# A change to a kernel

A Trainium2 kernel in raw Bass. Each change is traced through the code before it is run; then its result is given, and at the end why.

## The inputs

From the reference program:

~~~python
D_MODEL = 1024
BATCH = 1
SEQ = 512
DEPTH = 1
CHUNK = 64
N_META = 16
Q_BLOCK = 128
EPS = 1e-6
NEG_INF = -1e30
ROPE_BASE = 10000.0
FOX_HEADS = 8
FOX_HEAD_DIM = D_MODEL // (2 * FOX_HEADS)
FOX_WIDTH = FOX_HEADS * FOX_HEAD_DIM
MLA_HEADS = 8
MLA_NOPE_DIM = 64
MLA_ROPE_DIM = 32
MLA_V_DIM = D_MODEL // (2 * MLA_HEADS)
MLA_Q_RANK = D_MODEL // 4
MLA_KV_RANK = D_MODEL // 8
MLA_QK_DIM = MLA_NOPE_DIM + MLA_ROPE_DIM
MLA_WIDTH = MLA_HEADS * MLA_V_DIM
D_MIX = FOX_WIDTH + MLA_WIDTH
IN_SPLITS = (FOX_WIDTH, FOX_WIDTH, FOX_WIDTH, FOX_HEADS, FOX_WIDTH,
             MLA_Q_RANK, MLA_KV_RANK, MLA_ROPE_DIM, MLA_WIDTH)
D_IN = sum(IN_SPLITS)
CTX_LEN = 256
GRID_W = 64
D_MIX_2 = D_MODEL
HEAD_DIM = 64
ATT_HEADS = 8
ATT_KV_HEADS = 2
GQA_GROUP = ATT_HEADS // ATT_KV_HEADS
D_ATT = ATT_HEADS * HEAD_DIM
D_ATT_KV = ATT_KV_HEADS * HEAD_DIM
ATT_SCALE = HEAD_DIM ** -0.5
ROPE_THETA = 10000.0
ROPE_PAIRS = HEAD_DIM // 4
RWKV_HEADS = 8
RWKV_HEAD = 64
D_DECAY_LORA = 64
def setup_inputs(seed=0):
    out = dict(first_inputs(seed))
    for name, value in second_inputs(seed + 1).items():
        if name != "x":
            out[name + "_2"] = value
    return out
def setup_inputs(seed=0):
    import zlib
    import numpy as np
    out = dict(_drawn_inputs(seed))
    spreads = {}
    factors = {'q_norm': 4.3,
     'kv_norm': 2.828,
     'ctx_2': 4.161,
     'c_ctx_2': 3.316,
     'b_ada_2': 7.604,
     'q_gain_2': 8.0,
     'k_gain_2': 8.0,
     'decay_up_2': 8.0,
     'iclr_a0_2': 5.594,
     'iclr_up_2': 3.306,
     'k_k_2': 3.521,
     'k_a_2': 3.224,
     'lnx_g_2': 8.0,
     'lnx_b_2': 54.134,
     'ln1_b_2': 2.947,
     'ln2_b_2': 2.918}
    for name, (base, spread) in spreads.items():
        noise = np.random.default_rng([zlib.crc32(name.encode()), seed]).standard_normal(out[name].shape)
        drawn = base * np.exp(spread * noise) if base else spread * noise
        out[name] = __import__('jax').numpy.asarray(drawn.astype(out[name].dtype))
    for name, factor in factors.items():
        out[name] = (out[name] * factor).astype(out[name].dtype)
    return out
~~~

## The kernel

This version passes the check below. Parts that the changes do not touch are left out, as marked.

~~~python
from contextlib import ExitStack
import concourse.bass as bass
from concourse import mybir
F32 = mybir.dt.float32
ALU = mybir.AluOpType
ACT = mybir.ActivationFunctionType
AX = mybir.AxisListType.X
P = 128
D = 1024
KT = D // P
SEQ, META, CTX = 512, 16, 256
QT = SEQ // P
TOK2 = CTX + SEQ
H = 8
HD = 64
CH = 64
NOPE, ROPE, QK = 64, 32, 96
EXP, CAP = 16, 64
RING = 4
# ... lines 20 to 23 left out
FOX_SCALE, MLA_SCALE, GQA_SCALE = HD ** -0.5, QK ** -0.5, HD ** -0.5
# ... lines 25 to 28 left out
for _name, _w in (("ident", 128), ("causal", 128), ("chunkmask", 128), ("mcos", 80),
                  ("msin", 80), ("acos", 128), ("asin", 128), ("strict", 128), ("incl", 128),
                  ("pair0", 128), ("level", 128), ("levelT", 6 * 128), ("ident2", 64), ("seg", 512), ("headsum", 32),
                  ("headspread", 512), ("slot", 64), ("blockones", 128), ("groupsum", 2)):
# ... lines 33 to 35 left out
VEC = {}
_at = 0
for _name, _w in (("norm_pre", 8), ("q_norm", 2), ("kv_norm", 1), ("b_f", 1), ("cvec", 16), ("b_ada", 48),
                  ("mu", 14), ("w0", 8), ("a0", 8), ("k_k", 4), ("k_a", 4), ("r_k", 4), ("lnx_g", 4), ("lnx_b", 4)):
    VEC[_name] = (_at, _w)
    _at += _w
NVEC = _at
(LOAD, PROJ1, FOX, MLAPREP, MLA, OUT1, MOD, PROJ2, GQA, RWKV, RWPOST, OUT2, ROUTE, GATHER, EXPERTS,
 FINAL) = range(16)
N_SCAN = 25
LIVES = [
    ("const", NCONST, LOAD, FINAL), ("vec", NVEC, LOAD, FINAL), ("small", 512, LOAD, FINAL),
    ("xin", 5 * D, LOAD, LOAD), ("junk", D, LOAD, MOD), ("junk2", D, OUT2, FINAL),
# ... lines 49 to 62 stand in the diff
    ("gqT", 8 * 512, PROJ2, GQA), ("gkT", TOK2, PROJ2, GQA),
    ("raw", 2 * 772, PROJ2, PROJ2), ("nbr", 2 * 770, PROJ2, PROJ2),
    ("rT", 4 * SEQ, PROJ2, RWPOST), ("kT", 4 * TOK2, PROJ2, RWPOST), ("vT", 4 * TOK2, PROJ2, RWPOST),
    ("wal", TOK2, PROJ2, RWKV), ("gl", TOK2, PROJ2, RWPOST),
# ... lines 67 to 80 left out
def place():
    placed, at = [], {}
    for name, size, a, b in sorted(LIVES, key=lambda t: (-(t[3] - t[2]), -t[1])):
# ... lines 84 to 86 left out
                break
            off = max(off, o + s)
        placed.append((off, size, a, b))
        at[name] = (off, size)
# ... lines 91 to 112 stand in the diff
JOBS += [(PROJ2, "gq", _i, "a") for _i in range(4)]
JOBS += [(PROJ2, "gkv", _i, "a") for _i in range(6)]
JOBS += [(PROJ2, "rw", _i, "a") for _i in range(14)]
EXP_ORDER = []
for _e in range(EXP + 1):
    EXP_ORDER += [("gu", _e, 0)] * (_e < EXP) + [("down", _e - 1, 0)] * (_e > 0) + [("gu", _e, 1)] * (_e < EXP)
EXP_READS = [(k, 2 * e + n + 1 if k == "gu" else e + 1) for k, e, n in EXP_ORDER for _ in range(2)]
def unit_list(w):
    def cols(m, lo, n):
# ... lines 122 to 131 stand in the diff
    units += [cols(w["w_out_2"][0], lo, 512) for lo in (0, 512)]
    for kind, e, n in EXP_ORDER:
        if kind == "gu":
            units += [cols(w["exp_w_gate_2"][0, e], n * 512, 512), cols(w["exp_w_up_2"][0, e], n * 512, 512)]
# ... lines 136 to 150 left out
def emptied(n):
    return JOBS[n][3], sum(j[3] == JOBS[n][3] for j in JOBS[:n + 1])
def program(nc, w, out):
    at, top = place()
    with ExitStack() as ctx:
# ... lines 156 to 160 left out
        def sem(name):
            if name not in sems:
                sems[name] = ctx.enter_context(nc.semaphore(name))
            return sems[name]
        def stage(name):
            return sem(next(k for k, v in STAGES.items() if name in v))
        def after(name):
            return stage(name), next(v.index(name) + 1 for v in STAGES.values() if name in v)
        def T(name, lo=0, n=None, p=(0, P)):
            off, size = at[name]
            assert lo + (size - lo if n is None else n) <= size, name
            return arena[p[0]:p[1], off + lo:off + (size if n is None else lo + n)]
        def C(name, lo=0, n=None, p=(0, P)):
            off, size = CONST[name]
            return T("const", off + lo, size - lo if n is None else n, p)
# ... lines 176 to 178 left out
        def small(n):
            small_at[0] += n
            assert small_at[0] <= 512
            return T("small", small_at[0] - n, n)
        def bank(b, lo=0, n=BANK, p=(0, P)):
            return PS[p[0]:p[1], b * BANK + lo:b * BANK + lo + n]
        def bc(ap, n):
            return ap.unsqueeze(2).broadcast_to([ap.shape[0], ap.shape[1], n])
        def rep(ap, n):
            return ap.unsqueeze(1).broadcast_to([ap.shape[0], n, ap.shape[1]])
        def unit(i):
# ... lines 190 to 196 stand in the diff
        mss, mstd, mrs = small(10), small(10), small(10)
        omsc = small(32)
        wcs = (small(8), small(8))
# ... lines 200 to 205 stand in the diff
            e.drain()
            e.sem_inc(sem("phase_left"), 1)
            phase_n[e] = phase_n.get(e, 0) + 1
            e.wait_ge(sem("phase_left"), 4 * phase_n[e])
        def chain(e, name):
            n = [0]
            def link(ins):
                n[0] += 1
                ins.then_inc(sem(name), 1)
                e.wait_ge(sem(name), n[0])
                return ins
            return link
        def unit_wait(pe, i):
            pe.wait_ge(sem(f"unit_loaded{i % RING}"), 16 * (i // RING + 1))
        LAST_OF_UNIT = {U_UP: ("mq", 3), U_UP + 1: ("mk", 7), U_IN2: ("gq", 3), U_IN2 + 1: ("gkv", 5),
                        U_IN2 + 2: ("rw", 3), U_IN2 + 3: ("rw", 7), U_IN2 + 4: ("rw", 11), U_IN2 + 5: ("rw", 13)}
# ... lines 222 to 228 stand in the diff
            if U_OUT2 <= i < U_EXP:
                return sem("y2_done"), i - U_OUT2 + 1
            if i >= U_EXP:
                return (sem("gu_done"), EXP_READS[i - U_EXP][1]) if EXP_READS[i - U_EXP][0] == "gu" else \
                    (sem("down_done"), EXP_READS[i - U_EXP][1])
# ... lines 234 to 248 stand in the diff
                if mean:
                    act.wait_ge(sem("nmean_ready"), NMEANS[tag] + i + 1)
                link(act.activation(T(junk, 0, D, (0, n)), src, ACT.Square,
                                    bias=st_nmean[0:n, i:i + 1] if mean else 0.0,
                                    accum_out=st_ss[0:n, i:i + 1]))
            act.sem_inc(stage(f"{tag}_ss"), 1)
            k = len(srcs)
            act.wait_ge(*after(f"{tag}_var"))
            act.activation(st_std[:, 0:k], st_var[:, 0:k], ACT.Sqrt).then_inc(stage(f"{tag}_std"), 1)
# ... lines 258 to 261 left out
        def stats_dve(dve, link, tag, k, mean, eps):
            dve.wait_ge(*after(f"{tag}_ss"))
            dve.tensor_scalar(st_var[:, 0:k], st_ss[:, 0:k], 1.0 / D, eps, ALU.mult, ALU.add)\
                .then_inc(stage(f"{tag}_var"), 1)
            dve.wait_ge(*after(f"{tag}_std"))
# ... lines 267 to 271 left out
        fkT = T("fkT").rearrange("p (m t) -> p m t", t=528)
        fv = T("fv").rearrange("p (t n) -> p t n", n=512)
        mqT = T("mqT").rearrange("p (h t) -> p h t", t=SEQ)
        mkT = T("mkT").rearrange("p (h t) -> p h t", t=528)
        mv = T("mv").rearrange("p (t n) -> p t n", n=512)
        gqT = T("gqT").rearrange("p (j t) -> p j t", t=SEQ)
        gkv = T("gkv").rearrange("p (t n) -> p t n", n=256)
        mixR = T("mixR").rearrange("p (t n) -> p t n", n=D)
# ... lines 280 to 345 left out
        def att_act(act, kind, base, scale):
            for i in range(32 + 2):
                if i < 32:
# ... lines 349 to 353 left out
                    act.activation(prob[:, g % 2, 0:n], PS[:, (g % 2) * 1024:(g % 2) * 1024 + n], ACT.Exp,
                                   bias=nbias[:, i:i + 1], scale=scale, accum_out=rsum[:, i:i + 1])\
# ... lines 356 to 366 left out
        def att_dve(dve, link, kind, base, scale, dest, gate):
            for i in range(32 + 3):
# ... lines 369 to 382 left out
                if i >= 3 and (i - 3) % 8 == 7:
# ... lines 384 to 388 left out
                    src = bank(6 + (g // 8) % 2).rearrange("p (h n) -> p h n", n=64)
                    ins = dve.tensor_tensor(o, src, bc(rinv[:, qt * 8:qt * 8 + 8], 64), ALU.mult)
                    ins.then_inc(sem("heads_out"), 1)
                    if gate is not None:
                        dve.wait_ge(sem("heads_out"), g // 8 + 1)
                        link(dve.tensor_tensor(dest[:, qt, :], dest[:, qt, :], gate[:, qt, :], ALU.mult))
# ... lines 395 to 418 stand in the diff
            elif name == "ada":
                u = unit(FIRST_OF_UNIT[(name, i)])
                for k in range(2):
                    for gp in range(4):
                        mm = pe.matmul(bank(A, 0, 512, (32 * gp, 32 * gp + 32)), csil[:, 2 * gp + k, :],
                                       u[:, 2 * gp + k, :], start=(k == 0), stop=(k == 1))
# ... lines 425 to 432 stand in the diff
                    for k in range(2):
                        mm = pe.matmul(bank(b, 0, n), cqT[:, k, i * P:i * P + P], u[:, k, lo:lo + n],
                                       start=(k == 0), stop=(k == 1))
            elif name == "mv":
                u = unit(U_UP + 1)[:, 0, :].rearrange("p (h a n) -> p h a n", h=8, a=2)
# ... lines 438 to 451 left out
            else:
                u = unit(U_IN2 + 2 + i // 4)
                for b, t0, n in ((A, CTX, SEQ), (B, 0, CTX)):
                    if (i < 4 or i == 13) and b == B:
                        continue
                    for k in range(KT):
# ... lines 458 to 465 stand in the diff
                    continue
                if (name, i) in FIRST_OF_UNIT:
                    unit_wait(pe, FIRST_OF_UNIT[(name, i)])
                if n >= 4:
                    e, c = emptied(n - 4)
                    pe.wait_ge(sem("slot_dve" if e == "d" else "slot_act"), c)
                if before:
                    before(name, i)
                job_matmuls(pe, name, i, n % 4).then_inc(sem("job_done"), 1)
        fgate = T("fgate").rearrange("p (t n) -> p t n", n=512)
        mgate = T("mgate").rearrange("p (t n) -> p t n", n=512)
        qrow = T("qrow").rearrange("p (t n) -> p t n", n=768)
        gq = T("gq").rearrange("p (t n) -> p t n", n=512)
# ... lines 479 to 484 left out
        def job_empty(e, is_act, name, i, s):
            A, B = 2 * s, 2 * s + 1
            rows = META if i == 4 else P
            def copy(dst, src):
                return e.activation(dst, src, ACT.Copy) if is_act else e.tensor_copy(dst, src)
            if name == "fq":
                copy(fqT[0:64, 2 * i, :], bank(A, 0, 512, (0, 64)))
                return copy(fqT[0:64, 2 * i + 1, :], bank(A, 0, 512, (64, 128)))
# ... lines 493 to 515 stand in the diff
            if name == "mq":
                return copy(qrow[:, i, :], PS[:, A * BANK:A * BANK + 768])
            if name == "mv":
                return copy(mv[0:rows, i, :], bank(A, 0, 512, (0, rows)))
# ... lines 520 to 532 left out
        def jobs_empty(e, which, phase, after=None):
            for n, (ph, name, i, eng) in enumerate(JOBS):
                if ph != phase or eng != which:
                    continue
                e.wait_ge(sem("job_done"), n + 1)
                job_empty(e, which == "a", name, i, n % 4).then_inc(sem("slot_dve" if which == "d" else "slot_act"), 1)
                if name == "ada":
                    e.wait_ge(sem("slot_act"), emptied(n)[1])
                    e.sem_inc(sem("ada_rows"), 1)
                if name == "rw":
                    e.wait_ge(sem("slot_act"), emptied(n)[1])
                    e.sem_inc(sem("raw_ready"), 1)
                if after:
                    after(name, i)
        ident = C("ident")
        xin = T("xin").rearrange("p (t d) -> p t d", d=D)
# ... lines 549 to 551 left out
        mod = T("mod").rearrange("p (c v) -> p c v", v=2)
        ctxr = T("ctx").rearrange("p (t d) -> p t d", d=D)
        lnx = T("lnx").rearrange("p (t d) -> p t d", d=D)
# ... lines 555 to 594 left out
        def affine_norm(dve, link, tag, gb, ready=None):
            stats_dve(dve, link, tag, 4, True, LN_EPS)
            dve.wait_ge(sem(f"{gb}_loaded"), 16)
            for t in range(4):
# ... lines 599 to 601 left out
                ins = dve.tensor_tensor(x2[:, t, :], x2[:, t, :], T(gb, D, D), ALU.add)
# ... lines 603 to 610 left out
        def rwkv_pe(pe):
# ... lines 612 to 723 left out
            for j in range(4):
                if j >= 2:
                    pe.wait_ge(sem("rw_out"), j - 1)
                A = 3 * (j % 2)
# ... lines 728 to 788 left out
        def rwkv_dve(dve, link):
            kk_k = VEC["k_k"][0]
            for j in range(4):
                link(dve.tensor_scalar(kkT[:, j, :], kT[:, j, :], T("vec", kk_k + j, 1), None, ALU.mult))
                dve.tensor_tensor(kk_sq(j), kkT[:, j, :], kkT[:, j, :], ALU.mult).then_inc(sem("kksq_ready"), 1)
            def add_offsets(g):
                dve.wait_ge(sem("lora_done"), g + 1)
                for d in range(2):
                    dve.tensor_tensor(by("sg", d), hb(0, 6 + d), bc(T("vec", VEC["w0"][0] + 4 * d, 4), 64), ALU.add)
                    ins = dve.tensor_tensor(by("a", d), hb(1, 6 + d), bc(T("vec", VEC["a0"][0] + 4 * d, 4), 64), ALU.add)
# ... lines 799 to 803 left out
                dve.tensor_tensor_scan(W["P"][:, 0:256], C("seg", 0, 256), W["sg"][:, 0:256], 0.0, ALU.mult, ALU.add)
                dve.tensor_tensor_scan(W["P"][:, 256:512][:, ::-1], C("seg", 256, 256)[:, ::-1],
                                       W["sg"][:, 256:512][:, ::-1], 0.0, ALU.mult, ALU.add)\
# ... lines 807 to 809 left out
            def decayed(g):
# ... lines 811 to 813 left out
                for d in range(2):
                    tok = step_tok(g, d)
                    ins = dve.scalar_tensor_tensor(out=alrt[g % 2][:, 0, 4 * d:4 * d + 4, :],
                                                   in0=kkT[:, :, tok:tok + 64], scalar=-1.0,
                                                   in1=by("Ee", d), op0=ALU.mult, op1=ALU.mult)
                if g >= 4:
                    for d in range(2):
                        tok = step_tok(g, d) - CTX
                        ins = dve.tensor_tensor(alrt[g % 2][:, 1, 4 * d:4 * d + 4, :], rT[:, :, tok:tok + 64],
# ... lines 823 to 828 left out
            for j in range(4):
                dve.wait_ge(sem("kk_spread"), j + 1)
                A = 4 * (j % 2) * BANK
# ... lines 832 to 835 left out
            for g in range(12):
                lat = g >= 4
                for d in range(2):
# ... lines 839 to 845 left out
                    ins = dve.tensor_tensor(by("AakT", d), wide(d, 1)[:, :, 0:64], mask("strict", d), ALU.mult)
                    if lat:
                        ins = dve.tensor_tensor(by("ArkT", d), wide(d, 1)[:, :, 64:128], mask("incl", d), ALU.mult)
                    ins.then_inc(sem("ak_ready"), 1)
# ... lines 850 to 881 left out
                dve.scalar_tensor_tensor(out=rk_prod(j), in0=rT[:, j, :], scalar=T("vec", VEC["r_k"][0] + j, 1),
                                         in1=kT[:, j, CTX:TOK2], op0=ALU.mult, op1=ALU.mult)\
# ... lines 884 to 891 left out
            dve.tensor_scalar(yvar, yvar, 1.0 / 64, GN_EPS, ALU.mult, ALU.add).then_inc(stage("yvar_ready"), 1)
            dve.wait_ge(*after("ystd_ready"))
            link(dve.reciprocal(yst, ystd))
            dve.tensor_tensor(y3, y3, bc(yst, 64), ALU.mult).then_inc(stage("yn_ready"), 1)
            for j in range(4):
                A = 3 * (j % 2)
                dve.wait_ge(sem("rw_cols"), j + 1)
                link(dve.tensor_tensor(W["U"], vT[:, j, CTX:TOK2], bank(A + 1), ALU.mult))
                dve.wait_ge(sem("yn_affine"), j + 1)
                link(dve.tensor_tensor(rwT[:, j, :], rwT[:, j, :], W["U"], ALU.add))
# ... lines 902 to 908 stand in the diff
                if k >= 4:
                    pe.wait_ge(sem("xT_dve" if k % 2 == 0 else "xT_act"), (k - 4) // 2 + 1)
                A = 2 * (k % 4)
# ... lines 912 to 920 left out
            pe.wait_ge(*after("cq_scaled"))
# ... lines 922 to 930 left out
            mm.then_inc(stage("cq_turned"), 1)
            pe.wait_ge(*after("cqT_ready"))
            jobs_pe(pe, MLAPREP)
            n0 = [n for n, j in enumerate(JOBS) if j[0] == MLAPREP]
            for n in n0[-4:]:
                e, c = emptied(n)
                pe.wait_ge(sem("slot_dve" if e == "d" else "slot_act"), c)
# ... lines 938 to 951 left out
            for n in range(2):
                unit_wait(pe, U_OUT + n)
# ... lines 954 to 960 left out
            for k in range(KT):
                A = 2 * (k % 3)
                if k >= 3:
                    pe.wait_ge(sem("hT_ready"), k - 2)
                for t in range(6):
                    dst = bank(A, t * P, P) if t < 2 else bank(A + 1, (t - 2) * P, P)
# ... lines 967 to 971 left out
                pe.wait_ge(sem("slot_act"), emptied(n)[1])
# ... lines 973 to 995 left out
            mm.then_inc(stage("gt1_rep"), 1)
            pe.wait_ge(*after("gt1_ready"))
            for n in range(2):
                unit_wait(pe, U_OUT2 + n)
# ... lines 1000 to 1019 left out
            mm.then_inc(stage("logits_done"), 1)
# ... lines 1021 to 1023 left out
            mm.then_inc(stage("gt2_rep"), 1)
            pe.wait_ge(*after("aff_ready"))
            for t in range(4):
                mm = pe.transpose(bank(0, t * P, P, (0, EXP)), aff[:, t, :], ident)
            mm.then_inc(stage("aff_turned"), 1)
            pe.wait_ge(*after("rank_ready"))
# ... lines 1030 to 1032 left out
            mm.then_inc(stage("rank_turned"), 1)
# ... lines 1034 to 1050 left out
                    mm.then_inc(sem("hot_turned"), 1)
            phase_end(pe)
            experts_pe(pe)
            phase_end(pe)
# ... lines 1055 to 1068 stand in the diff
                A = 2 * (k % 4)
                act.activation(xT[:, k, 0:512], bank(A), ACT.Copy, scale=g[:, k:k + 1])
# ... lines 1071 to 1083 stand in the diff
            for t in range(4):
                link(act.activation(T("junk", 0, 256), cqkv[:, t, 0:256], ACT.Square, accum_out=mss[:, t:t + 1]))
            for t in range(5):
                n = META if t == 4 else P
                link(act.activation(T("junk", 0, 128, (0, n)), cqkv[0:n, t, 256:384], ACT.Square,
                                    accum_out=mss[0:n, 5 + t:6 + t]))
            act.sem_inc(stage("mss_ready"), 1)
            act.wait_ge(*after("mvar_ready"))
            act.activation(mstd, mss, ACT.Sqrt).then_inc(stage("mstd_ready"), 1)
            jobs_empty(act, "a", MLAPREP)
            act.wait_ge(sem("slot_act"), sum(j[3] == "a" for j in JOBS if j[0] <= MLAPREP))
# ... lines 1095 to 1114 left out
            def root_of_heads(name, i):
                if (name, i) == ("rw", 0):
                    act.wait_ge(*after("gvar_ready"))
                    act.activation(gstd, gss, ACT.Sqrt).then_inc(stage("gstd_ready"), 1)
# ... lines 1119 to 1122 left out
            for t in range(6):
                act.wait_ge(sem("qk_turned"), t + 1)
                b = t % 2
                ins = act.activation(T("gkT", t * P, P), bank(b, 0, P), ACT.Copy)
                if t >= 2:
                    for gg in range(2):
                        lo = gg * 64
                        ins = act.activation(gqT[lo:lo + 64, 4 * gg:4 * gg + 4, (t - 2) * P:(t - 1) * P],
                                             bank(2 + b, 0, 512, (lo, lo + 64)).rearrange("p (j t) -> p j t", j=4),
                                             ACT.Copy)
                ins.then_inc(sem("qkT_ready"), 1)
# ... lines 1134 to 1136 left out
            act.wait_ge(*after("kksum_done"))
            act.activation(kkn[0:8, 0, :], PS[0:8, 0:768], ACT.Sqrt).then_inc(stage("kkroot"), 1)
# ... lines 1139 to 1165 left out
            act.wait_ge(*after("yvar_ready"))
            act.activation(ystd, yvar, ACT.Sqrt).then_inc(stage("ystd_ready"), 1)
            for j in range(4):
                act.wait_ge(sem("rw_cols"), j + 1)
                act.activation(rwT[:, j, :], bank(3 * (j % 2)), ACT.Identity, scale=T("vec", VEC["lnx_g"][0] + j, 1),
                               bias=T("vec", VEC["lnx_b"][0] + j, 1)).then_inc(sem("yn_affine"), 1)
            phase_end(act)
            act.dma_start(T("x2"), x1_dram).then_inc(sem("x1_back"), 16)
            act.dma_start(T("ln1"), w["ln1"].broadcast_to([P, 2 * D])).then_inc(sem("ln1_loaded"), 16)
            act.wait_ge(*after("mix2_turned"))
            act.activation(T("mixT2"), PS[:, 0:2048], ACT.Copy).then_inc(stage("mixT2_ready"), 1)
            act.wait_ge(*after("gt1_rep"))
            act.activation(T("grow"), PS[:, 0:1024], ACT.Copy).then_inc(stage("gt1_ready"), 1)
# ... lines 1179 to 1183 left out
            act.wait_ge(*after("gt2_rep"))
            act.activation(T("grow2"), PS[:, 4 * BANK:6 * BANK], ACT.Copy).then_inc(stage("gt2_ready"), 1)
            act.wait_ge(*after("logits_in"))
            act.activation(T("aff"), T("aff"), ACT.Exp).then_inc(stage("aff_exp"), 1)
            phase_end(act)
            for k in range(KT):
                act.wait_ge(sem("gathered"), 2 * k + 2)
                act.activation(xinT[:, k, 512:1024], bank((2 * k + 1) % 6), ACT.Identity,
                               scale=omsc[:, 16 + k:17 + k], bias=mod[:, 24 + k, 0:1]).then_inc(sem("gather_act"), 1)
# ... lines 1193 to 1209 left out
            act.dma_start(T("ln2"), w["ln2"].broadcast_to([P, 2 * D])).then_inc(sem("ln2_loaded"), 16)
# ... lines 1211 to 1214 left out
            act.wait_ge(sem("out_stored"), 64)
        @block.vector
        def _(dve):
# ... lines 1218 to 1229 stand in the diff
                A = 2 * (k % 4)
                dve.tensor_scalar(xT[:, k, 0:512], bank(A), g[:, k:k + 1], None, ALU.mult)
# ... lines 1232 to 1253 stand in the diff
            dve.tensor_scalar(omsc[:, 8:16], mod[:, 8:16, 1], 1.0, None, ALU.add)
            dve.tensor_scalar(omsc[:, 16:24], mod[:, 32:40, 0], 1.0, None, ALU.add)
            phase_end(dve)
            dve.wait_ge(*after("mss_ready"))
            dve.tensor_scalar(mss[:, 0:5], mss[:, 0:5], 1.0 / 256, EPS1, ALU.mult, ALU.add)
            dve.tensor_scalar(mss[:, 5:10], mss[:, 5:10], 1.0 / 128, EPS1, ALU.mult, ALU.add)\
                .then_inc(stage("mvar_ready"), 1)
# ... lines 1261 to 1287 left out
            dve.wait_ge(*after("mstd_ready"))
            link(dve.reciprocal(mrs, mstd))
            for t in range(5):
# ... lines 1291 to 1293 left out
                ins = dve.tensor_scalar(cqkv[0:n, t, 256:384], cqkv[0:n, t, 256:384], mrs[0:n, 5 + t:6 + t], None,
                                        ALU.mult)
            ins.then_inc(stage("cq_scaled"), 1)
            dve.wait_ge(*after("cq_turned"))
# ... lines 1298 to 1303 left out
            dve.tensor_copy(T("krT", 512, META, (0, 32)), bank(5, 0, META, (0, 32))).then_inc(stage("cqT_ready"), 1)
            def rope_q(name, i):
                dve.wait_ge(sem("slot_dve"), emptied([n for n, j in enumerate(JOBS) if j[1:3] == (name, i)][0])[1])
# ... lines 1307 to 1335 left out
            for t in range(6):
                src = ctxr[:, t, :] if t < 2 else xres[:, t - 2, :]
                dve.tensor_scalar(lnx[:, t, :], src, st_rstd[:, t:t + 1], st_nb[:, t:t + 1], ALU.mult, ALU.add)\
                    .then_inc(sem("h_normed"), 1)
            for k in range(KT):
                dve.wait_ge(sem("h_turned"), k + 1)
                A = 2 * (k % 3)
# ... lines 1343 to 1347 left out
            dve.wait_ge(sem("slot_act"), emptied([n for n, j in enumerate(JOBS) if j[1:3] == ("gkv", 5)][0])[1])
# ... lines 1349 to 1361 left out
            def head_tile(t):
                k = gkv[:, t, 0:128].rearrange("p (h n) -> p h n", n=64)
                link(dve.tensor_tensor(k, k, bc(grs[:, 32 + 2 * t:34 + 2 * t], 64), ALU.mult))
                ins = dve.tensor_tensor(k, k, rep(T("gains", 64, 64), 2), ALU.mult)
# ... lines 1366 to 1376 left out
                for gg in range(2):
# ... lines 1378 to 1381 left out
                    ins = rope(qh[:, :, :, 0, :], qh[:, :, :, 1, :], c, s, o[:, :, :, 0, :], o[:, :, :, 1, :],
# ... lines 1383 to 1387 left out
            for i in range(14):
# ... lines 1389 to 1400 left out
                else:
                    dst = kT[:, i - 4, :] if i < 8 else vT[:, i - 8, :] if i < 12 else wal
# ... lines 1403 to 1482 left out
            def scatter_add(p2):
                for t in range(4):
                    for n in range(2):
# ... lines 1486 to 1489 left out
                        dst = x2[:, t, n * 512:n * 512 + 512]
                        dve.tensor_tensor(dst, dst, bank(6 + i % 2), ALU.add).then_inc(sem("added"), 1)
            for e in range(EXP):
# ... lines 1493 to 1504 left out
                for n in range(2):
                    g2 = T("grow2", n * 512, 512, (lo, lo + 64))
                    ins = dve.tensor_tensor(y[:, n * 512:n * 512 + 512], bank(5, 0, 512, (n * 64, n * 64 + 64)), g2,
# ... lines 1508 to 1516 left out
        def _(pool):
# ... lines 1518 to 1522 left out
            pool.wait_ge(sem("cum_ready"), 1)
            pool.dma_start(fkT[64:65, :, :], T("cum", 0, 528, (0, 8))).then_inc(sem("cum_moved"), 16)
# ... lines 1525 to 1558 left out
            def factors(g):
# ... lines 1560 to 1571 left out
                for d in range(2):
                    ins = pool.tensor_tensor(by("kd", d), by("kd", d), bc(ka, 64), ALU.mult)
# ... lines 1574 to 1577 left out
                for d in range(2):
                    tok = step_tok(g, d)
                    ins = pool.tensor_tensor(by("kd", d), by("kd", d), kT[:, :, tok:tok + 64], ALU.mult)
# ... lines 1581 to 1629 left out
        lo, o = slice(d * 64, d * 64 + 64), n64
        before = (s < o) if d == 0 else (s > o)
# ... lines 1632 to 1655 left out
    def cols(x, n):
        return np.asarray(x).reshape(n, P).T
    out = np.zeros((P, NVEC), np.float32)
    def put(name, x):
        lo, n = VEC[name]
# ... lines 1661 to 1692 left out
~~~

## The check

Each version is built for the chip and then run in the instruction-level simulator with its race detector on. The run must end, and the outputs must be finite and agree with the reference within bounds. A version can fail by a data race, a semaphore race, a deadlock, NaN or inf, wrong values, a read of memory that it has not written, or a refusal by the build. The simulator fills memory that was never written with NaN and refuses most reads of bytes that still belong to an earlier tile.

## Change 1, to the kernel above

~~~diff
--- before.py
+++ after.py
@@ -49,14 +49,14 @@
     ("xT", KT * 528, LOAD, PROJ1),
     ("fqT", 8 * SEQ, PROJ1, FOX), ("fkT", 8 * 528, PROJ1, FOX), ("fv", 5 * 512, PROJ1, FOX),
     ("cum", 528, PROJ1, FOX), ("fox_cum", 528, PROJ1, PROJ1), ("fgate", 4 * 512, PROJ1, FOX), ("mgate", 4 * 512, PROJ1, MLA),
-    ("cqkv", 5 * 416, PROJ1, MLAPREP), ("mixR", 4 * D, FOX, OUT1),
+    ("cqkv", 5 * 424, PROJ1, MLAPREP), ("mixR", 4 * D, FOX, OUT1),
     ("prob", 2 * 768, FOX, GQA), ("probT", 2 * 768, FOX, GQA),
     ("cqT", 2 * 512, MLAPREP, MLAPREP), ("ckvT", 528, MLAPREP, MLAPREP), ("krT", 528, MLAPREP, MLAPREP),
     ("qrow", 4 * 768, MLAPREP, MLAPREP), ("rtmp", 2 * 512, MLAPREP, MLAPREP), ("krow", 5 * 32, MLAPREP, MLAPREP),
     ("mqT", 8 * 512, MLAPREP, MLA), ("mkT", 8 * 528, MLAPREP, MLA), ("mv", 5 * 512, MLAPREP, MLA),
     ("mixT", 8 * SEQ, OUT1, OUT1), ("xres", 4 * D, OUT1, MOD), ("norm_post", D, OUT1, OUT1),
     ("ytmp", 2 * D, OUT1, OUT1),
-    ("mod", 96, PROJ1, FINAL), ("csil", 256, LOAD, PROJ1), ("adarow", 2 * 512, PROJ1, PROJ1), ("ctx", 2 * D, OUT1, MOD), ("lnx", 6 * D, MOD, MOD),
+    ("mod", 96, LOAD, FINAL), ("csil", 256, LOAD, PROJ1), ("adarow", 2 * 512, LOAD, PROJ1), ("ctx", 2 * D, OUT1, MOD), ("lnx", 6 * D, MOD, MOD),
     ("hT", KT * TOK2, MOD, PROJ2),
     ("gq", 4 * 512, PROJ2, PROJ2), ("gkv", 6 * 256, PROJ2, GQA), ("gsq", 512, PROJ2, PROJ2),
     ("gtmp", 2 * 256, PROJ2, PROJ2), ("gains", 128, PROJ2, PROJ2),
@@ -91,22 +91,26 @@
     top = max(o + s for o, s in at.values())
     assert top <= MAXF, (top, MAXF, sorted([(o + s, n) for n, (o, s) in at.items()])[-8:])
     return at, top
-JOBS = []
-_ada = 0
-for _name, _n, _engines in (("fq", 4, "da"), ("fk", 4, "da"), ("fv", 5, "da"), ("fgate", 4, "a"),
-                            ("cqkv", 5, "d"), ("mgate", 4, "a"), ("flog", 1, "d")):
+JOBS = [(LOAD, "ada", 0, "a"), (LOAD, "ada", 1, "a"), (LOAD, "adac", 0, "d"), (LOAD, "ada", 2, "a"),
+        (LOAD, "adac", 1, "d")]
+_ada = 3
+for _name, _n, _engines in (("cqkv", 4, "d"), ("fv", 4, "da"), ("meta", 1, "d"), ("flog", 1, "d"), ("fgate", 4, "a"),
+                            ("fq", 4, "da"), ("fk", 4, "da"), ("mgate", 4, "a")):
     for _i in range(_n):
         JOBS.append((PROJ1, _name, _i, _engines[_i % len(_engines)]))
-        if _i % 2 and _ada < 12:
-            if _ada:
-                JOBS.append((PROJ1, "adac", _ada - 1, "d"))
-            JOBS.append((PROJ1, "ada", _ada, "a"))
+        if (_i % 2 and _name != "fv" or _name == "meta") and _ada <= 12:
+            if _ada < 12:
+                JOBS.append((PROJ1, "ada", _ada, "a"))
+            JOBS.append((PROJ1, "adac", _ada - 1, "d"))
             _ada += 1
-JOBS.append((PROJ1, "adac", 11, "d"))
+assert _ada == 13
 PROJ1_UNITS = []
-for _, _name, _i, _ in JOBS:
-    if _name == "ada" or (_name != "adac" and _i == 0):
+for _ph, _name, _i, _ in JOBS:
+    if _name == "ada" or (_name not in ("adac", "meta", "flog") and _i == 0):
         PROJ1_UNITS.append((_name, _i))
+PERM = ()
+U_UP = len(PROJ1_UNITS)
+U_OUT, U_IN2, U_OUT2, U_EXP = U_UP + 2, U_UP + 4, U_UP + 10, U_UP + 12
 JOBS += [(MLAPREP, "mq", _i, "d") for _i in range(4)]
 JOBS += [(MLAPREP, "mv", _i, "a") for _i in range(5)]
 JOBS += [(MLAPREP, "mk", _i, "a") for _i in range(8)]
@@ -122,10 +126,11 @@
         return (m[:, lo:lo + n].rearrange("(k p) n -> p k n", p=P), m.shape[0] // P, n)
     w_in, w2 = w["w_in"][0], w["w_in_2"][0]
     part = {"fq": (0, 512), "fk": (512, 512), "fv": (1024, 512), "fgate": (1544, 512), "cqkv": (2056, 416),
-            "mgate": (2472, 512), "flog": (1536, 8)}
+            "mgate": (2472, 512)}
     units = []
     for name, i in PROJ1_UNITS:
-        units.append(cols(w["w_ada_2"][0], i * 512, 512) if name == "ada" else cols(w_in, *part[name]))
+        src, k, n = cols(w["w_ada_2"][0], i * 512, 512) if name == "ada" else cols(w_in, *part[name])
+        units.append((src, k, n + 8 if name == "cqkv" else n))
     units += [cols(w["w_uq"][0], 0, 768), cols(w["w_ukv"][0], 0, 1024)]
     units += [cols(w["w_out"][0], lo, 512) for lo in (0, 512)]
     units += [cols(w2, lo, n) for lo, n in ((0, 512), (512, 256), (768, 512), (1280, 512), (1792, 512), (2304, 256))]
@@ -190,7 +195,7 @@
             _, k, n = units[i]
             return ring[:, i % RING, 0:k * n].rearrange("p (k n) -> p k n", k=k)
         units = unit_list(w)
-        U_UP, U_OUT, U_IN2, U_OUT2, U_EXP = 19, 21, 23, 29, 31
+        UNIT_OF = {n: i for i, (n, _) in enumerate(PROJ1_UNITS) if n != "ada"}
         st_sum, st_nmean, st_ss, st_var, st_std, st_rstd, st_nb = (small(6) for _ in range(7))
         mx, nbias, rsum, rinv = (small(32) for _ in range(4))
         gss, gstd, grs = small(44), small(44), small(44)
@@ -200,6 +205,7 @@
         yst, yvar, ystd = small(32), small(32), small(32)
         rmx, rsm, rri = small(4), small(4), small(4)
         m8 = small(8)
+        ada_sum = small(16).rearrange("p (b c v) -> p b c v", b=2, v=2)
         block = ctx.enter_context(nc.Block())
         phase_n = {}
         def phase_end(e):
@@ -222,7 +228,7 @@
         def last_read(i):
             if i < U_UP:
                 name, j = PROJ1_UNITS[i]
-                last = (name, j) if name == "ada" else (name, max(a[2] for a in JOBS if a[1] == name))
+                last = (name, j) if name == "ada" else ("meta", 0) if name in ("cqkv", "fv") else (name, 3)
                 return sem("job_done"), [n for n, a in enumerate(JOBS) if a[1:3] == last][0] + 1
             if U_OUT <= i < U_IN2:
                 return sem("y_done"), i - U_OUT + 1
@@ -234,15 +240,20 @@
             return sem("job_done"), [n for n, j in enumerate(JOBS) if j[1:3] == LAST_OF_UNIT[i]][0] + 1
         @block.sync
         def _(sp):
-            sp.dma_start(T("const"), w["consts"]).then_inc(sem("const_loaded"), 16)
             sp.dma_start(T("vec"), w["vecs"]).then_inc(sem("vec_loaded"), 16)
             xin = T("xin").rearrange("p (t d) -> p t d", d=D)
-            sp.dma_start(xin[:, 0:4, :], w["x"][0].rearrange("(t p) d -> p t d", p=P)).then_inc(sem("x_loaded"), 16)
+            for t in range(4):
+                sp.dma_start(xin[:, t, :], w["x"][0, t * P:(t + 1) * P, :]).then_inc(sem(f"x_loaded{t}"), 16)
+            sp.dma_start(T("const"), w["consts"]).then_inc(sem("const_loaded"), 16)
             sp.dma_start(xin[0:META, 4, :], w["meta"]).then_inc(sem("meta_loaded"), 16)
             for i, (src, k, n) in enumerate(units):
                 if i >= RING:
                     sp.wait_ge(*last_read(i - RING))
-                sp.dma_start(unit(i), src).then_inc(sem(f"unit_loaded{i % RING}"), 16)
+                if i == UNIT_OF["cqkv"]:
+                    sp.dma_start(unit(i)[:, :, 416:424], w["w_in"][0][:, 1536:1544].rearrange("(k p) n -> p k n", p=P))\
+                        .then_inc(sem("flog_loaded"), 16)
+                sp.dma_start(unit(i)[:, :, 0:416] if i == UNIT_OF["cqkv"] else unit(i), src)\
+                    .then_inc(sem(f"unit_loaded{i % RING}"), 16)
         NMEANS = {"hs": 0, "z1": 6, "f": 10, "o": 14}
         def stats_act(act, link, tag, srcs, mean, junk):
             for i, (src, n) in enumerate(srcs):
@@ -395,24 +406,38 @@
         xT = T("xT").rearrange("p (k t) -> p k t", t=528)
         hT = T("hT").rearrange("p (k t) -> p k t", t=TOK2)
         cqT = T("cqT").rearrange("p (k t) -> p k t", t=512)
-        cqkv = T("cqkv").rearrange("p (t n) -> p t n", n=416)
-        UNIT_OF = {n: i for i, (n, _) in enumerate(PROJ1_UNITS) if n != "ada"}
+        cqkv = T("cqkv").rearrange("p (t n) -> p t n", n=424)
         csil = T("csil").rearrange("p (k v) -> p k v", v=32)
         def job_matmuls(pe, name, i, s):
             A, B = 2 * s, 2 * s + 1
             rows = META if i == 4 else P
-            if name in ("fq", "fk", "flog"):
+            if name == "fq":
                 u = unit(UNIT_OF[name])
-                m = 8 if name == "flog" else P
-                for dst, t0, n in ((bank(A, 0, 512, (0, m)), 0, 512), (bank(B, 0, META, (0, m)), 512, META)):
-                    if name == "fq" and t0:
-                        continue
+                for k in range(KT):
+                    mm = pe.matmul(bank(A), u[:, k, i * P:i * P + P], xT[:, k, 0:512], start=(k == 0), stop=(k == KT - 1))
+            elif name == "fk":
+                u = unit(UNIT_OF[name])
+                for b, t0 in ((A, 0), (B, 264)):
                     for k in range(KT):
-                        mm = pe.matmul(dst, u[:, k, i * P:i * P + m], xT[:, k, t0:t0 + n],
+                        mm = pe.matmul(bank(b, 0, 264), u[:, k, i * P:i * P + P], xT[:, k, t0:t0 + 264],
                                        start=(k == 0), stop=(k == KT - 1))
+            elif name == "meta":
+                pe.wait_ge(sem("flog_loaded"), 16)
+                fvu, cqu = unit(UNIT_OF["fv"]), unit(UNIT_OF["cqkv"])
+                for k in range(KT):
+                    for lo, u, c, n in ((0, fvu, 0, 256), (32, fvu, 256, 256), (64, cqu, 0, 212), (96, cqu, 212, 212)):
+                        mm = pe.matmul(bank(A, 0, n, (lo, lo + META)), xT[:, k, 512:528], u[:, k, c:c + n],
+                                       start=(k == 0), stop=(k == KT - 1))
+            elif name == "flog":
+                pe.wait_ge(sem("slot_dve"), emptied([n for n, j in enumerate(JOBS) if j[1] == "meta"][0])[1])
+                for t in range(4):
+                    pe.transpose(bank(A, t * P, P, (0, 8)), cqkv[:, t, 416:424], ident)
+                mm = pe.transpose(bank(B, 0, META, (0, 8)), cqkv[0:META, 4, 416:424], ident[0:META, 0:META])
             elif name in ("fv", "fgate", "cqkv", "mgate"):
                 u = unit(UNIT_OF[name])
                 n = u.shape[2]
+                if name == "cqkv":
+                    pe.wait_ge(sem("flog_loaded"), 16)
                 for k in range(KT):
                     mm = pe.matmul(bank(A, 0, n, (0, rows)), xT[:, k, i * P:i * P + rows], u[:, k, :],
                                    start=(k == 0), stop=(k == KT - 1))
@@ -425,8 +450,7 @@
             elif name == "adac":
                 pe.wait_ge(sem("ada_rows"), i + 1)
                 for m in range(4):
-                    mm = pe.matmul(bank(A, 2 * m, 2), T("adarow", i % 2 * 512 + m * P, P), C("groupsum"),
-                                   start=True, stop=True)
+                    mm = pe.transpose(bank(A, m * P, P), T("adarow", i % 2 * 512 + m * P, P), ident)
             elif name == "mq":
                 u = unit(U_UP)
                 for b, lo, n in ((A, 0, 512), (B, 512, 256)):
@@ -458,8 +482,9 @@
                         mm = pe.matmul(bank(b, 0, n), u[:, k, (i % 4) * P:(i % 4) * P + P], hT[:, k, t0:t0 + n],
                                        start=(k == 0), stop=(k == KT - 1))
             return mm
-        FIRST_OF_UNIT = {**{n: i for i, n in enumerate(PROJ1_UNITS)}, ("mq", 0): 19, ("mv", 0): 20, ("gq", 0): 23, ("gkv", 0): 24, ("rw", 0): 25,
-                         ("rw", 4): 26, ("rw", 8): 27, ("rw", 12): 28}
+        FIRST_OF_UNIT = {**{n: i for i, n in enumerate(PROJ1_UNITS)}, ("mq", 0): U_UP, ("mv", 0): U_UP + 1,
+                         ("gq", 0): U_IN2, ("gkv", 0): U_IN2 + 1, ("rw", 0): U_IN2 + 2, ("rw", 4): U_IN2 + 3,
+                         ("rw", 8): U_IN2 + 4, ("rw", 12): U_IN2 + 5}
         def jobs_pe(pe, phase, before=None):
             for n, (ph, name, i, _) in enumerate(JOBS):
                 if ph != phase:
@@ -493,23 +518,31 @@
             if name == "fk":
                 for q in range(2):
                     half = (q * 64, q * 64 + 64)
-                    copy(fkT[0:64, 2 * i + q, 0:512], bank(A, 0, 512, half))
-                    ins = copy(fkT[0:64, 2 * i + q, 512:528], bank(B, 0, META, half))
+                    copy(fkT[0:64, 2 * i + q, 0:264], bank(A, 0, 264, half))
+                    ins = copy(fkT[0:64, 2 * i + q, 264:528], bank(B, 0, 264, half))
                 return ins
+            if name == "meta":
+                copy(fv[0:META, 4, 0:256], bank(A, 0, 256, (0, META)))
+                copy(fv[0:META, 4, 256:512], bank(A, 0, 256, (32, 32 + META)))
+                copy(cqkv[0:META, 4, 0:212], bank(A, 0, 212, (64, 64 + META)))
+                return copy(cqkv[0:META, 4, 212:424], bank(A, 0, 212, (96, 96 + META)))
             if name == "ada":
                 if i >= 2:
                     e.wait_ge(sem("job_done"), 1 + [n for n, j in enumerate(JOBS) if j[1:3] == ("adac", i - 2)][0])
                 return copy(T("adarow", i % 2 * 512, 512), bank(A))
             if name == "adac":
-                return e.tensor_tensor(mod[:, 4 * i:4 * i + 4, :],
-                                       bank(A, 0, 8).rearrange("p (c v) -> p c v", v=2),
+                sums = ada_sum[:, i % 2]
+                e.tensor_reduce(sums, bank(A).rearrange("p (c g r) -> p c r g", c=4, g=4)[:, :, 0:2, :], AX, ALU.add)\
+                    .then_inc(sem("ada_summed"), 1)
+                e.wait_ge(sem("ada_summed"), len([j for j in range(i + 1) if j not in PERM]))
+                return e.tensor_tensor(mod[:, 4 * i:4 * i + 4, :], sums,
                                        bc(T("vec", VEC["b_ada"][0] + 4 * i, 4), 2), ALU.add)
             if name == "fv":
                 return copy(fv[0:rows, i, :], bank(A, 0, 512, (0, rows)))
             if name in ("fgate", "mgate"):
                 return e.activation((fgate if name == "fgate" else mgate)[:, i, :], bank(A), ACT.Silu)
             if name == "cqkv":
-                return copy(cqkv[0:rows, i, :], bank(A, 0, 416, (0, rows)))
+                return copy(cqkv[:, i, :], bank(A, 0, 424))
             if name == "flog":
                 copy(T("cum", META, 512, (0, 8)), bank(A, 0, 512, (0, 8)))
                 return copy(T("cum", 0, META, (0, 8)), bank(B, 0, META, (0, 8)))
@@ -902,7 +935,11 @@
                 dve.tensor_tensor(rwT[:, j, :], rwT[:, j, :], bank(A + 2), ALU.mult).then_inc(sem("rw_out"), 1)
         @block.tensor
         def _(pe):
+            pe.wait_ge(sem("csil_ready"), 1)
             pe.wait_ge(sem("const_loaded"), 16)
+            jobs_pe(pe, LOAD)
+            pe.wait_ge(sem("slot_act"), sum(j[3] == "a" for j in JOBS if j[0] == LOAD))
+            pe.wait_ge(sem("slot_dve"), sum(j[3] == "d" for j in JOBS if j[0] == LOAD))
             for t in range(5):
                 pe.wait_ge(sem("x_scaled"), t + 1)
             for k in range(KT):
@@ -1055,14 +1092,16 @@
         @block.scalar
         def _(act):
             link = chain(act, "act_chain")
-            act.wait_ge(sem("x_loaded"), 16)
+            act.wait_ge(sem("vec_loaded"), 16)
+            act.wait_ge(*after("csil_clear"))
+            act.activation(csil[:, :, 0:2], T("vec", VEC["cvec"][0], 16).rearrange("p (k v) -> p k v", v=2), ACT.Silu)\
+                .then_inc(sem("csil_ready"), 1)
             act.wait_ge(sem("meta_loaded"), 16)
-            act.wait_ge(*after("small_clear"))
+            for t in range(4):
+                act.wait_ge(sem(f"x_loaded{t}"), 16)
             stats_act(act, link, "xs", [(xin[:, t, :], P) for t in range(4)] + [(xin[0:META, 4, :], META)],
                       False, "junk")
-            act.wait_ge(sem("vec_loaded"), 16)
-            act.wait_ge(*after("csil_clear"))
-            act.activation(csil[:, :, 0:2], T("vec", VEC["cvec"][0], 16).rearrange("p (k v) -> p k v", v=2), ACT.Silu)
+            jobs_empty(act, "a", LOAD)
             g = T("vec", VEC["norm_pre"][0], 8)
             for k in range(1, KT, 2):
                 act.wait_ge(sem("x_turned"), k + 1)
@@ -1071,13 +1110,16 @@
                 act.activation(xT[:, k, 512:528], bank(A + 1, 0, META), ACT.Copy, scale=g[:, k:k + 1])\
                     .then_inc(sem("xT_act"), 1)
             phase_end(act)
-            jobs_empty(act, "a", PROJ1)
-            act.wait_ge(*after("flog_ready"))
-            z = T("cum", 0, 528, (0, 8))
-            lz = T("junk", 0, 528, (0, 8))
-            link(act.activation(lz, z, ACT.Abs))
-            link(act.activation(lz, lz, ACT.Exp, scale=-1.0))
-            act.activation(lz, lz, ACT.Ln, bias=1.0).then_inc(stage("logf_ready"), 1)
+            def log_of_forget(name, i):
+                if (name, i) != ("fgate", 1):
+                    return
+                act.wait_ge(*after("flog_ready"))
+                z = T("cum", 0, 528, (0, 8))
+                lz = T("junk", 0, 528, (0, 8))
+                link(act.activation(lz, z, ACT.Abs))
+                link(act.activation(lz, lz, ACT.Exp, scale=-1.0))
+                act.activation(lz, lz, ACT.Ln, bias=1.0).then_inc(stage("logf_ready"), 1)
+            jobs_empty(act, "a", PROJ1, log_of_forget)
             phase_end(act)
             att_act(act, "fox", 0, FOX_SCALE)
             phase_end(act)
@@ -1218,12 +1260,13 @@
             link = chain(dve, "dve_chain")
             dve.memset(T("small"), 1.0).then_inc(stage("small_clear"), 1)
             dve.memset(T("csil"), 0.0).then_inc(stage("csil_clear"), 1)
+            dve.wait_ge(sem("vec_loaded"), 16)
             stats_dve(dve, link, "xs", 5, False, EPS1)
             for t in range(5):
                 n = META if t == 4 else P
                 dve.tensor_scalar(xin[0:n, t, :], xin[0:n, t, :], st_rstd[0:n, t:t + 1], None, ALU.mult)\
                     .then_inc(sem("x_scaled"), 1)
-            dve.wait_ge(sem("vec_loaded"), 16)
+            jobs_empty(dve, "d", LOAD)
             g = T("vec", VEC["norm_pre"][0], 8)
             for k in range(0, KT, 2):
                 dve.wait_ge(sem("x_turned"), k + 1)
@@ -1232,22 +1275,27 @@
                 dve.tensor_scalar(xT[:, k, 512:528], bank(A + 1, 0, META), g[:, k:k + 1], None, ALU.mult)\
                     .then_inc(sem("xT_dve"), 1)
             phase_end(dve)
-            jobs_empty(dve, "d", PROJ1)
-            z = T("cum", 0, 528, (0, 8))
-            dve.wait_ge(sem("slot_dve"), sum(j[3] == "d" for j in JOBS if j[0] <= PROJ1))
-            dve.tensor_scalar(z, z, T("vec", VEC["b_f"][0], 1, (0, 8)), None, ALU.add).then_inc(stage("flog_ready"), 1)
-            dve.wait_ge(*after("logf_ready"))
-            logf = T("junk", 0, 528, (0, 8))
-            link(dve.scalar_tensor_tensor(out=logf, in0=z, scalar=0.0, in1=logf, op0=ALU.min, op1=ALU.subtract))
-            zero = T("junk", 528, 496, (0, 8))
-            link(dve.memset(T("junk", 528, 496, (0, 8)), 0.0))
-            cumt = T("fox_cum", 0, 528, (0, 8))
-            link(dve.tensor_tensor_scan(cumt[:, 0:264], logf[:, 0:264], zero[:, 0:264], 0.0, ALU.add, ALU.add))
-            link(dve.tensor_tensor_scan(cumt[:, 264:528], logf[:, 264:528], zero[:, 0:264], cumt[:, 263:264],
-                                        ALU.add, ALU.add))
-            dve.tensor_scalar(T("cum", 0, 512, (0, 8)), cumt[:, META:528], -1.0 / FOX_SCALE, None, ALU.mult)
-            dve.tensor_scalar(T("cum", 512, META, (0, 8)), cumt[:, 0:META], -1.0 / FOX_SCALE, None, ALU.mult)\
-                .then_inc(sem("cum_ready"), 1)
+            def forget_sums(name, i):
+                z = T("cum", 0, 528, (0, 8))
+                if name == "flog":
+                    dve.wait_ge(sem("slot_dve"), emptied([n for n, j in enumerate(JOBS) if j[1] == "flog"][0])[1])
+                    dve.tensor_scalar(z, z, T("vec", VEC["b_f"][0], 1, (0, 8)), None, ALU.add)\
+                        .then_inc(stage("flog_ready"), 1)
+                if (name, i) != ("fq", 0):
+                    return
+                dve.wait_ge(*after("logf_ready"))
+                logf = T("junk", 0, 528, (0, 8))
+                link(dve.scalar_tensor_tensor(out=logf, in0=z, scalar=0.0, in1=logf, op0=ALU.min, op1=ALU.subtract))
+                zero = T("junk", 528, 496, (0, 8))
+                link(dve.memset(T("junk", 528, 496, (0, 8)), 0.0))
+                cumt = T("fox_cum", 0, 528, (0, 8))
+                link(dve.tensor_tensor_scan(cumt[:, 0:264], logf[:, 0:264], zero[:, 0:264], 0.0, ALU.add, ALU.add))
+                link(dve.tensor_tensor_scan(cumt[:, 264:528], logf[:, 264:528], zero[:, 0:264], cumt[:, 263:264],
+                                            ALU.add, ALU.add))
+                dve.tensor_scalar(T("cum", 0, 512, (0, 8)), cumt[:, META:528], -1.0 / FOX_SCALE, None, ALU.mult)
+                dve.tensor_scalar(T("cum", 512, META, (0, 8)), cumt[:, 0:META], -1.0 / FOX_SCALE, None, ALU.mult)\
+                    .then_inc(sem("cum_ready"), 1)
+            jobs_empty(dve, "d", PROJ1, forget_sums)
             phase_end(dve)
             att_dve(dve, link, "fox", 0, FOX_SCALE, mixR[:, :, 0:512], fgate)
             dve.tensor_scalar(omsc[:, 0:8], mod[:, 8:16, 0], 1.0, None, ALU.add)
~~~

### Trace

1. The hunks, in order.
- LIVES: `cqkv` grows to 5\*424; `mod` and `adarow` start at LOAD.
- JOBS: LOAD jobs, new `meta` job, new order, computed `U_*` constants.
- `unit_list`: no `flog` unit; the `cqkv` unit is 424 wide.
- `UNIT_OF` moves up; `ada_sum = small(16)` is added.
- `last_read`: `cqkv` and `fv` end at `meta`.
- Sync: x loads as four DMAs on `x_loaded0..3`; `flog_loaded` is new.
- `job_matmuls`: `fk` split at 264, `meta` in four quadrants, `flog` and `adac` by transpose.
- `job_empty`: matching copies; `adac` reduces into `ada_sum`, with `ada_summed`.
- PE, ACT and DVE run LOAD jobs; the forget-gate arithmetic moves into callbacks.

2. The job list by hand. LOAD is ada0, ada1, adac0, ada2, adac1 (n=0..4). PROJ1 follows: cqkv0, cqkv1, ada3, adac2, cqkv2, cqkv3, ada4, adac3, fv0..fv3, meta, ada5, adac4, flog, fgate0, fgate1, ada6, adac5 and so on. Ada11 follows fk3, adac11 follows mgate1, and `_ada` ends at 13, so the assert holds.

3. Units: ada0, ada1, ada2, cqkv=3, ada3=4, ada4=5, fv=6, ada5=7, fgate=8, ada6=9, ada7=10, fq=11, ada8=12, ada9=13, fk=14, ada10=15, ada11=16, mgate=17. Hence `U_UP`=18. The old constants 19, 21, 23, 29, 31 differ by 2, 4, 10, 12, and the new formulas keep those gaps with one unit removed.

4. Is a ring slot overwritten while `meta` still needs it? Cqkv is in slot 3 and fv in slot 2. Unit 7 waits for `last_read(3)`, the `meta` job; unit 10 waits for `last_read(6)`, also `meta`. Ada5 comes after `meta` on PE, so waiting for that load cannot block `meta`. The last trips work too: units 18 and 19 wait for fk3 and ada10. No cycle.

5. Who writes the extra eight columns? The sync queue sends `unit(i)[:, :, 416:424]` on `flog_loaded` and the other 416 on `unit_loaded3`. Each DMA has its own semaphore, and PE waits for 16 on both before cqkv0. Mixing the two completions on one count with a wait for only 16 would be a hazard by the Trainium skill's DMA page; here the counts are separate. The DMA of unit 7 follows PE's `job_done`, so it follows both loads.

6. LOAD on PE. `csil_ready` is incremented by the Silu, which waited for `csil_clear`, so all 32 columns per k are written. Ada0 uses banks 0/1, ada1 2/3, adac0 4/5, ada2 6/7; adac1 reuses slot 0 after `emptied(0)`=("a",1). Then PE waits `slot_act` 3 and `slot_dve` 2, so the x transposes find empty banks. ACT and DVE reach `jobs_empty` after statistics that need only x, meta and each other. No circular wait.

7. Did removing `small_clear` expose `st_ss`? DVE issues the `small` memset, then the `csil` memset, and ACT waits for `csil_clear` before its Squares. The Trainium skill's PSUM page calls the Vector queue strict FIFO, and its Vector page has the next op not starting before the pipe empties, so the second memset's completion covers the first. Were both names on one stage semaphore, its count would cover both too; the table is left out. Closed.

8. `adac` arithmetic. Ada puts group gp at partitions 32gp, rows 0 and 1 carrying v. The transpose puts chunk m at columns m\*128, column 32g+r. The view `(c g r) -> p c r g` with r in 0:2 is [128,4,2,4]; reducing the innermost sums the four groups and gives [128,4,2]. This is what `groupsum` did. For i=0 the wait on `ada_summed` is 1, for i=11 it is 12; the bias add therefore reads finished sums. `vec_loaded` is now waited for ahead of LOAD jobs. Reuse of an `ada_sum` half two jobs later is ordered by the wait on `ada_summed` in the `adac` job between.

9. `adarow` reuse: ada2 waits for job adac0, ada11 for adac9; both stand earlier in PE's list. `ada_rows` rises in ada order, so adac i's wait for i+1 is exact.

10. Does `small` overflow? 42+128+132+30+32+16+96+12+8 = 496, and 16 more make 512. The assert is `<= 512`, met exactly. The `cqkv` entry grows by 40 columns, with lifetimes extended into LOAD; the arena's limit is not printed, so no total can be formed.

11. `meta` in PSUM. Four outputs of 16 partitions start at 0, 32, 64, 96 in one bank, all open across k. Does one `start` clear another's bits? The Trainium skill's PSUM page makes the zero region bank × written quadrant, so the four groups are independent. Copies start at legal quadrant partitions; the two halves of 212 fill all 424 columns of row tile 4, and 256+256 fill fv tile 4. Single-input copies raise no two-input quadrant problem.

12. `flog`: PE waits for `slot_dve` through `meta`, later than all cqkv copies on DVE, so columns 416:424 of tiles 0..4 are written. Outputs are [8,128] four times in bank A and [8,16] in bank B; the copies read exactly those into `cum` META: and 0:META. Orientation agrees with the removed matmul.

13. `fk`: 264+264 = 528 in two banks, start on each group, copies 0:264 and 264:528 into `fkT`. Right at first head and last.

14. Callback deadlock? DVE after flog waits for its own `slot_dve`, adds the bias, raises `flog_ready`. ACT after fgate1 waits for that; PE issued flog before fgate0. DVE waits for `logf_ready` only after fq0, when ACT's fgate1 is already reachable. The parameter named `after` shadows only inside `jobs_empty`; callbacks use the outer function. The bias add, `z` reads, scans and `cum` rewrites stay ordered by `logf_ready` and `link`.

15. Forecast: no fault is found. The riskiest access is `meta` reading unit 3 late, closed by `("meta", 0) if name in ("cqkv", "fv")`. What remains is the unseen arena limit and stage table. A pass is expected.

Verdict before the run: it passes the check (chance of passing: 85 in 100).

### Result

The version passed the check. It also gave the right result on a Trainium2 chip.

## Why change 1 passed

A near version deadlocked:

~~~text
DeadlockException: Deadlock detected!
simulate(): machine quiescent with 17 timeline(s) still parked — deadlock:
  core 0 I-10741: parked on SemWait { wait: SyncWait { sync_type: semaphore, id: 112, ant_name: Some("job_done"), wait_mode: sem_ge_imm, wait_value: Some(16), wait_reg: None }, receive_overhead_ns: 4 }
  core 0 I-12303: parked on SemWait { wait: SyncWait { sync_type: semaphore, id: 112, ant_name: Some("job_done"), wait_mode: sem_ge_imm, wait_value: Some(17), wait_reg: None }, receive_overhead_ns: 7 }
[cut]
~~~

From that version to this one:

~~~diff
--- before.py
+++ after.py
@@ -99,5 +99,5 @@
     for _i in range(_n):
         JOBS.append((PROJ1, _name, _i, _engines[_i % len(_engines)]))
-        if (_i % 2 or _name == "meta") and _ada <= 12:
+        if (_i % 2 and _name != "fv" or _name == "meta") and _ada <= 12:
             if _ada < 12:
                 JOBS.append((PROJ1, "ada", _ada, "a"))
~~~

The easiest place to break is ring slot 3. `cqkv` is unit 3 and `ada5` is unit 7, so the `ada5` load waits for `last_read(3)`, which this change sets to the `meta` job through `("meta", 0) if name in ("cqkv", "fv")`. PE takes jobs in list order, so `ada5` must come after `meta`. The line that ensures it is `if (_i % 2 and _name != "fv" or _name == "meta") and _ada <= 12:`, which gives fv0 to fv3 at n=13 to 16, meta 17 and ada5 18. The load then waits for `job_done` 18, which `meta` supplies.

In the near version the condition lacks `_name != "fv"`. Then fv1 is n=14, ada5 15, adac4 16 and meta 21. PE waits at `ada5` for a load that itself waits for `job_done` 22, which lies beyond that wait. The message fits: `job_done` 16 is the wait to empty ada5 and 17 the wait for adac4, likely ACT in I-10741 and DVE in I-12303. PE's and the sync queue's own waits are not in the printed part.

The deciding rule comes from the code: a slot's reload must not be needed by PE before the job that frees that slot.

The trace in hindsight. The forecast was right, and step 4 decided it: "Ada5 comes after `meta` on PE", recounted as n=18 after 17.

Step 7 is false in "the next op not starting before the pipe empties": the Vector page adds that a next op that is not held starts earlier, and that this gap is no data-visibility fence. Its other branch rests on the left-out stage table.

Step 6's "need only x, meta and each other" omits `vec_loaded`, which DVE now awaits before its statistics; no cycle follows.

Step 8's "This is what `groupsum` did" rests on left-out constant values. The pass settles the doubt over the arena limit and, in the simulator's run, the stage table. The sum of 512 for `small` recounts.

To carry over. When a change makes a later job the last reader of a ring slot, number the jobs and units, and check that the job using that slot's next load comes after that reader in PE's order.
